# Modulated residual stack of gated FFNs, delta-rule, latent-attention and state-space mixers

A Trainium2 kernel in raw Bass, and a series of changes to it. Each change is traced through the code, then its result is given.

The kernel runs a fixed chain of layers over a residual `x` kept in SBUF: four gated FFNs, a mixer of gated delta rule and latent attention, and a state-space mixer, each behind a modulated RMS norm. SP streams weight units into the four slots of `raw`, Pool splits each unit into `whi` and `wlo`, and PE runs three passes per unit so that the products keep the low part. ACT does the activations, squares and high-part copies, while DVE does the elementwise work, the low parts and the residual updates, and two-slot buffers such as `tmp` and `sq` pass tiles between engines. The order comes from explicit counting semaphores: `raw_full`, `lo_done` and `unit_done` pace the weights, and further counts pace the tiles of each phase, several of them started above zero to admit the first uses. DVE also waits on its own instructions, through `own` on `dve_step` or through a named count, where a later instruction reuses a slot.

## The inputs

The reference program's inputs, by name, type and shape:

~~~text
x: float32 [1, 512, 1024]
c: float32 [1, 1024]
positions: int32 [1, 512]
ada_w: float32 [2, 1024, 9216]
ada_b: float32 [2, 9216]
norm_g: float32 [2, 3, 1024]
ffn_w1: float32 [2, 2, 1024, 2816]
ffn_w3: float32 [2, 2, 1024, 2816]
ffn_w2: float32 [2, 2, 2816, 1024]
ev_w_in: float32 [1, 1024, 2760]
gdn_conv_w: float32 [1, 4, 1536]
gdn_A_log: float32 [1, 4]
gdn_dt_bias: float32 [1, 4]
gdn_norm_g: float32 [1, 128]
mla_q_norm_g: float32 [1, 384]
mla_w_uq: float32 [1, 384, 4, 192]
mla_kv_norm_g: float32 [1, 256]
mla_w_ukv: float32 [1, 256, 4, 256]
ev_w_out: float32 [1, 1024, 1024]
ssd_w_in: float32 [1, 1024, 5152]
ssd_conv_w: float32 [1, 4, 3072]
ssd_conv_b: float32 [1, 3072]
ssd_A_log: float32 [1, 32]
ssd_dt_bias: float32 [1, 32]
ssd_D: float32 [1, 32]
ssd_norm_g: float32 [1, 2048]
ssd_w_out: float32 [1, 2048, 1024]
final_g: float32 [1024]
~~~

## The kernel

This version passes the check below. Parts that the changes do not touch are left out, as marked.

~~~python
from contextlib import ExitStack
import numpy as np
import concourse.bass as bass
from concourse import mybir
F32 = mybir.dt.float32
F32R = mybir.dt.float32r
BF16 = mybir.dt.bfloat16
I32 = mybir.dt.int32
U8 = mybir.dt.uint8
ALU = mybir.AluOpType
ACT = mybir.ActivationFunctionType
AX_X = mybir.AxisListType.X
P = 128
D = 1024
SEQ = 512
DEPTH = 2
D_FF = 2816
EPS = 1e-6
KT = D // P
FT = D_FF // P
CH = 128
NB = SEQ // CH
HEADS = 4
GDN_TILES = 3 * HEADS
EV_TILES = GDN_TILES + HEADS + 1 + 3 + 2 + 1
MLA_RANKS = (384, 256)
SSD_H = 32
SSD_G = 4
SSD_XT = 16
SSD_CONV = SSD_XT + 2 * SSD_G
OD_TILES = SSD_CONV + SSD_XT + 1
RAW, HL = 4, 2
BIG_NEG = -3.0e38
LEVELS = [1, 2, 4, 8, 16, 32, 64]
PI = float(np.float32(3.1415925))
ROUND = 12582912.0
# ... lines 37 to 39 left out
        ("ev_in", EV_TILES, 8), ("uq", 3, 6), ("ukv", 2, 8), ("ev_out", 8, 8),
        ("up1", 2 * FT, 8), ("down1", 16, 11), ("up2", 2 * FT, 8), ("down2", 16, 11),
        ("od_in", OD_TILES, 8), ("od_out", 16, 8),
        ("up3", 2 * FT, 8), ("down3", 16, 11)):
    PHASES[_name] = (_u, _n, _nk)
    _u += _n
ADA_COLS = 384
ADA_G = 3 * D // ADA_COLS
ADA_AT = {"down0": (8, 4), "down1": (24, 2), "down2": (32, 4)}
VEC, _c = {}, 0
for _name, _n in (("c", 8), ("ada_b", 144), ("norm_g", 48), ("final_g", 8), ("gconv", 48), ("gdn_g", 1),
                  ("q_g", 3), ("kv_g", 2), ("sconv", 96), ("sconv_b", 24), ("ssd_d", 16), ("ssd_g", 16),
                  ("g_alog", 4), ("g_dtb", 4), ("s_alog", 32), ("s_dtb", 32), ("inv_freq", 1)):
    VEC[_name] = _c
    _c += _n
NVEC = _c
Q0, K0, V0, Z0, QN0, QPE0, KN0, VM0, KPE, CQ0, VB0, MT0, AT0, ST = 0, 4, 8, 12, 16, 20, 22, 26, 30, 31, 31, 35, 39, 43
B0, C0, SZ0 = 16, 20, 24
MIDS = 44
class Tally:
    def __init__(self, sem, n=0):
        self.sem, self.n, self.k = sem, n, 0
    def inc(self, ins):
        ins.then_inc(self.sem, 1)
        self.n = self.n + 1
        self.k += 1
    def enter(self, i, per):
        self.base, self.per, self.k0 = self.n, per, self.k
        self.n = self.base + i * per
    def leave(self, count):
        assert self.k - self.k0 == self.per, (self.k - self.k0, self.per)
        self.n = self.base + count * self.per
def one(ap):
    return ap.rearrange("p a n -> p (a n)")
def build(nc, src, out, dbg):
    ctx = ExitStack()
    with ctx:
        def sb(name, shape, dt=F32):
            return ctx.enter_context(nc.sbuf_tensor(name, shape, dt))
        def sem(name):
            return ctx.enter_context(nc.semaphore(name))
        with nc.sbuf_tensor("h_f", [P, 16, SEQ], F32) as h_f:
            pass
        with nc.sbuf_tensor("ada_w_sb", [P, 2, KT, ADA_COLS], F32) as ada_sb:
# ... lines 84 to 86 left out
        with nc.sbuf_tensor("mid_f", [P, MIDS, SEQ], F32) as mid:
# ... lines 88 to 116 left out
        hstate = sb("hstate", [P, NB - 1, SEQ])
        epsc = sb("epsc", [P, 4])
        ps = [ctx.enter_context(nc.psum_tensor(f"bank{i}", [P, SEQ], F32)) for i in range(8)]
        const_in = sem("const_in"); x_in = sem("x_in"); stored = sem("stored"); dbg_out = sem("dbg_out")
        raw_full = [sem(f"raw_full{i}") for i in range(RAW)]
        hi_done = sem("weight_hi_done"); lo_done = sem("weight_lo_done")
        unit_done = sem("unit_done"); pool_turn = sem("pool_turn")
        ada_full = [sem("ada_full0"), sem("ada_full1")]
        ada_done = sem("ada_acc_done"); mod_sum = sem("mod_summed")
        consts = sem("consts_ready"); cact_done = sem("cact_done")
        x_ready = sem("x_ready"); sq_done = sem("sq_done"); ss_add = sem("ss_add"); ss_sum = sem("ss_summed")
        rstd_ready = sem("rstd_ready"); ln_ready = sem("ln_ready")
        ht_ready = sem("h_scaled"); hhi_done = sem("h_hi_done"); hlo_done = sem("h_lo_done")
# ... lines 130 to 133 left out
        S = {}
        def named(*names):
            for n in names:
                S[n] = sem(n)
# ... lines 138 to 150 left out
        def vcol(name, i=0):
            return vec[:, VEC[name] + i:VEC[name] + i + 1]
        block = ctx.enter_context(nc.Block())
        def used(u):
            return u + 1 + HL
        def x_at(n, m):
            return KT * n + m + 1
        def ss_at(n, m):
            return KT * n + m + 1 + 2
        def gd(name):
            i = ["beta", "g", "gc", "nbeta", "nbe", "ke", "egl", "ngc", "eg", "glast", "z", "t0", "t1", "t2", "t3",
                 "t4", "t5"].index(name)
            return small[:, i // 8, (i % 8) * 16:(i % 8) * 16 + 16]
        def sd(name):
            return small[:, ["dt", "da", "acs", "nacs", "de", "cd", "t0", "t1", "t2", "t3"].index(name), :]
        rows = gate_s[:, 0, :]
        gcrow = ssacc[0:HEADS, :]
        acrow = ssacc[0:SSD_H, :]
        acc_flat = ada_acc[:, :, :].rearrange("p a n -> p (a n)")[:, 0:SEQ]
        lvl_in = h_f[:, 12:16, :].rearrange("p a n -> p (a n)")[:, 0:2 * len(LEVELS) * P].bitcast(I32)
        def xde_at(q):
            return rstd[:, :] if q % 2 == 0 else acc_flat
        def hst(b):
            return hstate[:, b - 1, :]
        def chunk(b):
            return slice(b * CH, (b + 1) * CH)
        NQ = len(LEVELS) * HEADS
# ... lines 178 to 180 left out
        def pj_ready(t):
            u, v = PHASES["uq"][0], PHASES["ukv"][0]
            if t < 6:
                return (unit_done, used(u + t // 2)) if t % 2 else (S["pj_ps"], t // 2 + 1)
            if t < 10:
                return (unit_done, used(v)) if t == 9 else (S["pj_ps"], t - 6 + 4)
            return (unit_done, used(v + 1)) if t == 13 else (S["pj_ps"], t - 10 + 7)
        @block.sync
        def _(sp):
            def unit(u, w_ap, nk):
                u0, di = u
                s = u0 % RAW
                sp.wait_ge(lo_done, u0 + di + 1)
                sp.dma_start(raw[:, s, 0:nk * P], w_ap).then_inc(raw_full[s], 16)
            def run(name, w, f=None, extra=None):
                u0, n, nk = PHASES[name]
                n4 = n // 4 if n >= 8 else 0
                def at(j):
                    a = w[f] if f is not None else w
                    return a[bass.ds(j, 1), :, :].rearrange("a p n -> (a p) n")
# ... lines 201 to 208 left out
            def ada(g0, gi):
                sp.wait_ge(ada_done, g0 + gi + 1)
                sp.dma_start(ada_sb[:, g0 % 2, :, :],
                             src["ada"][bass.ds(g0 + gi, 1), :, :].rearrange("a p (k n) -> (a p) k n", k=KT)
                             ).then_inc(ada_full[g0 % 2], 16)
            def ada_extra(name):
                g0, per = ADA_AT[name]
                u0 = PHASES[name][0]
                def extra(i, j):
                    if j == 1:
                        sp.wait_ge(unit_done, used(u0 - 1))
                    if j in (1, 3):
                        h = per // 2
                        for q in range(h):
                            ada(g0 + (j // 2) * h + q, i * per)
                return extra
            for g in range(ADA_G):
                if g == ADA_G - 2:
                    for j in range(4):
                        u0, n, nk = PHASES["up0"]
                        sp.dma_start(raw[:, j, 0:nk * P], src["up"][0, j]).then_inc(raw_full[j], 16)
                ada(g, 0)
            u0, n, nk = PHASES["up0"]
# ... lines 232 to 248 left out
                sp.wait_ge(out_ready, kt + 1)
                sp.dma_start(out[kt], mid[:, kt, :]).then_inc(stored, 16)
            sp.wait_ge(stored, 16 * KT)
        @block.gpsimd
        def _(pool):
            pool.sem_inc(lo_done, RAW)
            def unit(u0, di, nk):
                s, h = u0 % RAW, u0 % HL
                pool.wait_ge(raw_full[s], (u0 // RAW + 1) * 16 + di * (16 // RAW))
                pool.wait_ge(unit_done, u0 + di + 1)
                pool.sem_inc(pool_turn, 1)
                pool.tensor_scalar(whi[:, h, 0:nk * P], raw[:, s, 0:nk * P], 1.0, None, ALU.mult).then_inc(hi_done, 1)
                pool.wait_ge(hi_done, u0 + di + 1)
                pool.tensor_tensor(wlo[:, h, 0:nk * P], raw[:, s, 0:nk * P], whi[:, h, 0:nk * P].bitcast(F32),
                                   ALU.subtract).then_inc(lo_done, 1)
            for name, (u0, n, nk) in PHASES.items():
                n4 = n // 4 if n >= 8 else 0
                if n4:
                    with pool.Fori(0, n4) as i:
                        for j in range(4):
                            unit(u0 + j, i * 4, nk)
                for j in range(4 * n4, n):
                    unit(u0 + j, 0, nk)
        @block.tensor
        def _(pe):
            mm = pe.matmul
            pe.sem_inc(unit_done, HL)
            pe.sem_inc(mod_sum, 2)
            pe.wait_ge(consts, 1)
            def split_ready(u0, di):
                pe.wait_ge(lo_done, u0 + di + 1 + RAW)
            def passes(bank, u0, k, hi, lo, start, stop, w_at=None):
                s = u0 % HL
                c = slice(k * P, (k + 1) * P) if w_at is None else w_at
                mm(bank, wlo[:, s, c], hi, start=start, stop=False)
                mm(bank, whi[:, s, c], lo, start=False, stop=False)
                return mm(bank, whi[:, s, c], hi, start=False, stop=stop)
            def ffn_up(f):
                u0, n, nk = PHASES[f"up{f}"]
                q0 = FT * f
                hl0 = KT * {0: 0, 1: 2, 2: 3, 3: 5}[f]
                def body(i, first):
                    for t in range(2):
                        pe.wait_ge(prod_done, q0 + i * 2 + t + 1)
                        for w in range(2):
                            uu = u0 + 2 * t + w
                            split_ready(uu, i * 4)
                            for k in range(KT):
                                if first and t == 0 and w == 0:
                                    pe.wait_ge(hlo_done, hl0 + k + 1)
                                last = passes(ps[2 * t + w][:, :], uu, k, h_hi[:, k, :], h_lo[:, k, :], k == 0, k == KT - 1)
                            last.then_inc(unit_done, 1)
                body(0, True)
                with pe.Fori(1, n // 4) as i:
                    body(i, False)
            def mod_group(g0, gi):
                pe.wait_ge(ada_done, g0 + gi + 1 + 2)
                for c in range(3):
                    last = mm(ps[6][:, bass.ds(3 * g0 + c + gi * 3, 1)],
                              ada_acc[:, g0 % 2, c * P:(c + 1) * P], ones[:, 0:1], start=True, stop=True)
                last.then_inc(mod_sum, 1)
            def ffn_down(f):
                name = f"down{f}"
                u0, n, nk = PHASES[name]
                nv = {0: 1, 1: 3, 2: 4, 3: 6}[f]
                def body(i, first):
                    for t in range(2):
                        pe.wait_ge(x_ready, x_at(nv, 0) + i * 2 + t - 2)
                        for w in range(2):
                            uu = u0 + 2 * t + w
                            split_ready(uu, i * 4)
                            if first and t == 0:
                                pe.wait_ge(midlo_done, FT * f + 11 * (w + 1))
                            for k in range(11):
                                kk = 11 * w + k
                                last = passes(ps[4 + t][:, :], uu, k, mid_hi[:, kk, :], mid_lo[:, kk, :], kk == 0, kk == 21)
                            last.then_inc(unit_done, 1)
                        if name in ADA_AT:
                            g0, per = ADA_AT[name]
                            for q in range(per // 2):
                                mod_group(g0 + t * (per // 2) + q, i * per)
                body(0, True)
                with pe.Fori(1, n // 4) as i:
                    body(i, False)
            def norm_sum(n):
                pe.wait_ge(ss_add, ss_at(n, KT - 1))
                mm(ps[7][:, :], ones[:, :], ssacc[:, :], start=True, stop=True).then_inc(ss_sum, 1)
# ... lines 336 to 342 left out
            def proj_tile(u0, j, di, bank, free, freed, hl0=None):
                pe.wait_ge(free, freed + di + 1)
                split_ready(u0 + j, di)
                for k in range(KT):
                    if hl0 is not None:
                        pe.wait_ge(hlo_done, hl0 + k + 1)
                    last = passes(ps[bank][:, :], u0 + j, k, h_hi[:, k, :], h_lo[:, k, :], k == 0, k == KT - 1)
                last.then_inc(unit_done, 1)
# ... lines 351 to 603 left out
            def ssd_L(h):
                if h >= 2:
                    pe.wait_ge(S["L_sb"], h - 1)
                mm(ps[h % 2][:, :], ident[0:32, h:h + 1].to_broadcast([32, P]), acrow, start=True, stop=False)
                mm(ps[h % 2][:, :], ident_b[:, :], neg_b[:, :].unsqueeze(1).to_broadcast([P, NB, P]), start=False, stop=True
                   ).then_inc(S["L_ps"], 1)
            def ssd_E(j):
                if j:
                    pe.wait_ge(S["E_sb"], j)
                for par in range(2):
                    last = mm(ps[2][64 * par:64 * par + 64, CH:SEQ], ident[0:SSD_H, 2 * j + par:2 * j + par + 1].to_broadcast([SSD_H, 64]),
                              acrow[:, CH:SEQ], start=True, stop=True)
                last.then_inc(S["E_ps"], 1)
            def ssd_states(g):
                for b in range(NB - 1):
                    q = 3 * g + b
                    pe.wait_ge(S["xde"], q + 1)
                    if q:
                        pe.wait_ge(S["st_up"], q)
                    mm(ps[3][:, :], mid[:, MIDS - 4 + b, g * P:(g + 1) * P], xde_at(q), start=True, stop=True
                       ).then_inc(S["st_ps"], 1)
# ... lines 625 to 652 left out
            for g in range(SSD_G):
                for t in range(4):
                    q = 4 * g + t
                    pe.wait_ge(S["ysq"], q + 1)
                    if t == 0 and g >= 2:
                        pe.wait_ge(S["yln"], g - 1)
                    mm(ps[6 + g % 2][:, :], ones[:, :], sq[:, q % 2, :], start=t == 0, stop=t == 3).then_inc(S["ysum"], 1)
            u0 = PHASES["od_out"][0]
            for m in range(KT):
                pe.wait_ge(x_ready, x_at(5, m) - 2)
                for w in range(2):
                    uu = u0 + 2 * m + w
                    split_ready(uu, 0)
                    for k in range(8):
                        kk = 8 * w + k
                        if m == 0:
                            pe.wait_ge(S["ylo"], kk + 1)
                        last = passes(ps[4 + m % 2][:, :], uu, k, mid_hi[:, kk, :], mid_lo[:, kk, :], kk == 0, kk == 15)
                    last.then_inc(unit_done, 1)
            norm_sum(5)
            ffn_up(3)
# ... lines 674 to 676 left out
        def _(act):
            fn = act.activation
            step = Tally(act_step)
            for d, a in ((vec[:, :], src["vec"]), (ident[:, :], src["ident"]), (ones[:, :], src["ones"]),
                         (tri[:, :], src["tri"]), (rot[:, :], src["rot"]), (qmask[:, :], src["qmask"]),
                         (tmp[:, 0, 0:P], src["neg"]), (tmp[:, 0, P:2 * P], src["pos_mask"]),
                         (lvl_in, src["lvl"])):
                act.dma_start(d, a).then_inc(const_in, 16)
            act.dma_start(pos[:, :], src["positions"].to_broadcast([P, SEQ])).then_inc(const_in, 16)
            for kt in range(KT):
                act.dma_start(x[:, kt, :], src["x"][kt]).then_inc(x_in, 16)
            act.wait_ge(const_in, 16 * 10)
            fn(cact[:, :], vec[:, VEC["c"]:VEC["c"] + KT], ACT.Silu).then_inc(cact_done, 1)
            act.wait_ge(x_in, 16 * KT)
            def squares(n, m, dm):
                act.wait_ge(x_ready, x_at(n, m) + dm)
                act.wait_ge(ss_add, KT * n + m + 1 + dm)
                fn(sq[:, m % 2, :], x[:, bass.ds(m + dm, 1), :].rearrange("p a n -> p (a n)"), ACT.Square
                   ).then_inc(sq_done, 1)
            def inv_root(dst, bank, n_mean, read, ready, count):
                fn(dst, bank, ACT.Ln, bias=epsc[:, 0:1], scale=1.0 / n_mean).then_inc(read, 1)
                act.wait_ge(read, count)
                fn(dst, dst, ACT.Exp, scale=-0.5).then_inc(ready, 1)
            def norm(n):
                act.wait_ge(ss_sum, n + 1)
                inv_root(rstd[:, :], ps[7][:, :], D, ln_ready, rstd_ready, n + 1)
                if n < 6:
                    for kt in range(KT):
                        act.wait_ge(ht_ready, KT * n + kt + 1)
                        fn(h_hi[:, kt, :], tmp[:, kt % 2, :], ACT.Identity,
                           bias=mod[:, 24 * n + kt:24 * n + kt + 1]).then_inc(hhi_done, 1)
            def ffn_up(f):
                u0, n, nk = PHASES[f"up{f}"]
                q0 = FT * f
                with act.Fori(0, n // 4) as i:
                    for t in range(2):
                        act.wait_ge(unit_done, used(u0 + 2 * t) + i * 4)
                        act.wait_ge(prod_done, q0 + t + 1 + i * 2)
                        fn(gate_s[:, t, :], ps[2 * t][:, :], ACT.Silu).then_inc(silu_done, 1)
                        act.wait_ge(prod_done, q0 + t + 3 + i * 2)
                        act.copy(one(mid_hi[:, bass.ds(i * 2 + t, 1), :]), tmp[:, t, :]).then_inc(midhi_done, 1)
            def ffn_down(nv):
                with act.Fori(0, KT // 2) as i:
                    for t in range(2):
                        squares(nv, t, i * 2)
            for m in range(KT):
                squares(0, m, 0)
            norm(0)
            ffn_up(0)
            ffn_down(1)
            norm(1)
            with act.Fori(0, 4) as i:
                for j in range(4):
                    t = mid[:, bass.ds(i * 4 + j, 1), :].rearrange("p a n -> p (a n)")
                    act.wait_ge(S["evin_free"], 4 + j + 1 + i * 4)
                    fn(t, t, ACT.Silu).then_inc(S["evsilu"], 1)
            for t in range(9):
                if t < 8:
                    act.wait_ge(S["evsilu"], t + 1)
                    if t >= 2:
                        act.wait_ge(S["l2sum"], t - 1)
                    fn(sq[:, t % 2, :], mid[:, t, :], ACT.Square).then_inc(S["l2sq"], 1)
                if t >= 1:
                    r = t - 1
# ... lines 741 to 745 left out
                    fn(tmp[:, r % 2, :], tmp[:, r % 2, :], ACT.Exp, scale=-0.5,
                       bias=epsc[:, 1:2] if r < HEADS else epsc[:, 2:3]).then_inc(S["l2r"], 1)
            act.wait_ge(S["evin_free"], 4 + EV_TILES)
            act.wait_ge(S["l2sum"], 8)
            for a, nt in enumerate((3, 2)):
                for t in range(nt):
                    q = 3 * a + t
                    if q >= 2:
                        act.wait_ge(S["rsum"], q - 1)
                    fn(sq[:, q % 2, :], mid[:, CQ0 + q, :], ACT.Square).then_inc(S["rsq"], 1)
                act.wait_ge(S["rsum"], 3 * a + nt)
                inv_root((rstd, ssacc)[a][:, :], ps[6][:, :], MLA_RANKS[a], S["rln"], S["rr"], a + 1)
            for q in range(5):
                act.wait_ge(S["rt"], q + 1)
                act.copy(h_hi[:, q, :], tmp[:, q % 2, :]).then_inc(S["rhi"], 1)
            act.wait_ge(S["ba_e"], 1)
            baT = small[:, 9, 0:32].rearrange("p (b n) -> p b n", n=8)
            fn(gd("t1").rearrange("p (b n) -> p b n", n=4), baT[:, :, 0:4], ACT.Exp, scale=-1.0).then_inc(S["gate_a"], 1)
            fn(gd("t2"), gd("t0"), ACT.Exp, scale=-1.0).then_inc(S["gate_a"], 1)
            fn(cols[:, 0:4], vec[:, VEC["g_alog"]:VEC["g_alog"] + 4], ACT.Exp).then_inc(S["gate_a"], 1)
            act.wait_ge(S["gcols"], 1)
            fn(gd("ke"), gd("t0"), ACT.Exp).then_inc(S["gate_a"], 1)
            fn(gd("egl"), gd("glast"), ACT.Exp).then_inc(S["gate_a"], 1)
            fn(gd("eg"), gd("gc"), ACT.Exp).then_inc(S["gate_a"], 1)
            act.wait_ge(S["gate_a"], 6)
# ... lines 771 to 786 left out
            for b in range(NB):
                act.wait_ge(S["vn_ps"], b + 1)
                if b:
                    act.wait_ge(S["o_ps"], b)
                act.copy(tmp[:, 1, :], ps[1][:, :]).then_inc(S["vn_sb"], 1)
                act.wait_ge(S["o_ps"], b + 1)
                act.copy(mid[:, V0:V0 + HEADS, chunk(b)], ps[3][:, :].rearrange("p (h n) -> p h n", h=HEADS)
                         ).then_inc(S["o_sb"], 1)
            act.wait_ge(S["o_sb"], NB)
            for h in range(HEADS + 1):
                if h < HEADS:
                    if h >= 2:
                        act.wait_ge(S["osum"], h - 1)
                    fn(sq[:, h % 2, :], mid[:, V0 + h, :], ACT.Square).then_inc(S["osq"], 1)
                    act.wait_ge(S["osum"], h + 1)
                    if h >= 2:
                        act.wait_ge(S["ot"], h - 1)
                    inv_root(gate_s[:, h % 2, :], ps[4 + h % 2][:, :], P, S["oln"], S["orr"], h + 1)
                if h >= 1:
                    act.wait_ge(S["ot"], h)
                    act.copy(h_hi[:, h - 1, :], tmp[:, (h - 1) % 2, :]).then_inc(S["ohi"], 1)
            for a in range(2):
                act.wait_ge(S["trig_d"], a + 1)
                fn(mid[:, 4 + a, :], mid[:, 2 + a, :], ACT.Sin).then_inc(S["trig_a"], 1)
            scale = float((128 + 64) ** -0.5)
            for q in range(len(att_seq) + 1):
# ... lines 813 to 820 left out
                if q >= 1:
# ... lines 822 to 825 left out
                    if r >= 2:
                        act.wait_ge(S["av_ps"], r - 1)
                    act.copy(mid[:, 2 + r % 2, 0:nk], ps[2 + r % 2][:, 0:nk]).then_inc(S["pt_sb"], 1)
                    if b == NB - 1:
                        act.wait_ge(S["av_ps"], NB * (h + 1))
                        act.copy(h_hi[:, 4 + h, :], ps[4 + h % 2][:, :]).then_inc(S["av_hi"], 1)
            for m in range(KT):
                squares(2, m, 0)
            norm(2)
            ffn_up(1)
            ffn_down(3)
            norm(3)
            ffn_up(2)
            ffn_down(4)
            norm(4)
            with act.Fori(0, 10) as i:
                for j in range(4):
                    t = mid[:, bass.ds(i * 4 + j, 1), :].rearrange("p a n -> p (a n)")
                    act.wait_ge(S["odin_free"], 4 + j + 1 + i * 4)
                    fn(t, t, ACT.Silu).then_inc(S["odsilu"], 1)
            act.wait_ge(S["dt_e"], 1)
            fn(sd("t2"), sd("t1"), ACT.Exp, scale=-1.0).then_inc(S["dt_a"], 1)
            fn(sd("t3")[:, 0:SSD_H], vec[:, VEC["s_alog"]:VEC["s_alog"] + SSD_H], ACT.Exp).then_inc(S["dt_a"], 1)
            act.wait_ge(S["acl_d"], 1)
            fn(sd("de"), sd("t1"), ACT.Exp).then_inc(S["acl_a"], 1)
            fn(sd("cd"), sd("t0"), ACT.Exp).then_inc(S["acl_a"], 1)
            for g in range(SSD_G):
                act.wait_ge(S["cb_ps"], g + 1)
                act.copy(mid[:, B0 + g, :], ps[2 + g % 2][:, :]).then_inc(S["cb_sb"], 1)
            def ssd_L(h):
                act.wait_ge(S["L_ps"], h + 1)
                if h >= 2:
                    act.wait_ge(S["G_sb"], h - 1)
                for b in range(NB):
                    c = SSD_H * b + h
                    last = fn(tmp[:, h % 2, chunk(b)], ps[h % 2][:, chunk(b)], ACT.Exp, bias=sd("nacs")[:, c:c + 1])
                last.then_inc(S["L_sb"], 1)
            def ssd_E(j):
                act.wait_ge(S["E_ps"], j + 1)
                if j:
                    act.wait_ge(S["y_done"], j)
                fn(sq[:, 0, CH:SEQ], ps[2][:, CH:SEQ], ACT.Exp).then_inc(S["E_sb"], 1)
            ssd_L(0)
            ssd_L(1)
            ssd_E(0)
            for j in range(1, SSD_XT):
                ssd_L(2 * j)
                ssd_L(2 * j + 1)
                ssd_E(j)
            act.wait_ge(S["y_done"], SSD_XT)
            for g in range(SSD_G + 1):
                if g < SSD_G:
                    for t in range(4):
                        q = 4 * g + t
                        if q >= 2:
                            act.wait_ge(S["ysum"], q - 1)
                        fn(sq[:, q % 2, :], mid[:, q, :], ACT.Square).then_inc(S["ysq"], 1)
                    act.wait_ge(S["ysum"], 4 * g + 4)
                    if g >= 2:
                        act.wait_ge(S["yt"], 4 * (g - 1))
                    inv_root(gate_s[:, g % 2, :], ps[6 + g % 2][:, :], 4 * P, S["yln"], S["yrr"], g + 1)
                if g >= 1:
                    for q in range(4 * g - 4, 4 * g):
                        act.wait_ge(S["yt"], q + 1)
                        act.copy(mid_hi[:, q, :], tmp[:, q % 2, :]).then_inc(S["yhi"], 1)
            for m in range(KT):
                squares(5, m, 0)
            norm(5)
            ffn_up(3)
            ffn_down(6)
            norm(6)
        @block.vector
        def _(dve):
            tt, ts, stt = dve.tensor_tensor, dve.tensor_scalar, dve.scalar_tensor_tensor
            step = Tally(dve_step)
            def own(ins):
                step.inc(ins)
                dve.wait_ge(step.sem, step.n)
            for sm, k in ((x_ready, KT), (ada_done, 2), (ss_add, 2), (prod_done, 2), (S["evin_free"], 4),
                          (S["odin_free"], 4)):
                dve.sem_inc(sm, k)
            dve.memset(epsc[:, 0:1], EPS)
            dve.memset(epsc[:, 1:2], float(-0.5 * np.log(128.0)))
            dve.memset(epsc[:, 2:3], 0.0)
            dve.wait_ge(const_in, 16 * 10)
            dve.tensor_copy(ident_b[:, :], ident[:, :])
            dve.tensor_copy(neg_b[:, :], tmp[:, 0, 0:P])
            dve.tensor_copy(pos_b[:, :], tmp[:, 0, P:2 * P])
            dve.tensor_copy(lvl[:, :, :].rearrange("p a n -> p (a n)"), lvl_in)
            own(dve.memset(ssacc[:, :], 0.0))
            dve.sem_inc(consts, 1)
            def add_square(n, m, dm):
                dve.wait_ge(sq_done, KT * n + m + 1 + dm)
                dve.wait_ge(ss_add, KT * n + m + 2 + dm)
                tt(ssacc[:, :], ssacc[:, :], sq[:, m % 2, :], ALU.add).then_inc(ss_add, 1)
            def ada_group(g0, gi):
                s = g0 % 2
                dve.wait_ge(ada_full[s], 16 * (g0 // 2 + 1) + gi * 8)
                dve.wait_ge(mod_sum, g0 + 1 + gi)
                acc = ada_acc[:, s, :]
                own(ts(acc, ada_sb[:, s, 0, :], cact[:, 0:1], None, ALU.mult))
                for k in range(1, KT):
                    ins = stt(out=acc, in0=ada_sb[:, s, k, :], scalar=cact[:, k:k + 1], in1=acc, op0=ALU.mult, op1=ALU.add)
                    if k < KT - 1:
                        own(ins)
                ins.then_inc(ada_done, 1)
            def take_mod(s, last):
                dve.wait_ge(mod_sum, ADA_G * (last + 1) + 2)
                c = slice(24 * s, 24 * s + 24)
                b0 = VEC["ada_b"] + 24 * s
                own(tt(mod[:, c], ps[6][:, c], vec[:, b0:b0 + 24], ALU.add))
                g0 = VEC["norm_g"] + KT * s
                own(stt(out=moda[:, KT * s:KT * s + KT], in0=mod[:, 24 * s + 8:24 * s + 16], scalar=1.0,
                        in1=vec[:, g0:g0 + KT], op0=ALU.add, op1=ALU.mult))
                if s not in (1, 4):
                    g = mod[:, 24 * s + 16:24 * s + 24]
                    own(ts(g, g, 0.5, None, ALU.mult))
            def residual(nv, bank, m, dm):
                xm = one(x[:, bass.ds(m + dm, 1), :])
                g0 = 24 * (nv - 1) + 16 + m
                stt(out=xm, in0=bank, scalar=mod[:, bass.ds(g0 + dm, 1)], in1=xm, op0=ALU.mult, op1=ALU.add
                    ).then_inc(x_ready, 1)
            def norm(n):
                dve.wait_ge(rstd_ready, n + 1)
                if n == 6:
                    for kt in range(KT):
                        stt(out=mid[:, kt, :], in0=x[:, kt, :], scalar=vcol("final_g", kt), in1=rstd[:, :],
                            op0=ALU.mult, op1=ALU.mult).then_inc(out_ready, 1)
                    return
                def low(kt):
                    dve.wait_ge(hhi_done, KT * n + kt + 1)
                    stt(out=h_lo[:, kt, :], in0=tmp[:, kt % 2, :], scalar=mod[:, 24 * n + kt:24 * n + kt + 1],
                        in1=h_hi[:, kt, :].bitcast(F32), op0=ALU.add, op1=ALU.subtract).then_inc(hlo_done, 1)
                for kt in range(KT):
                    if kt >= 2:
                        low(kt - 2)
                        dve.wait_ge(hlo_done, KT * n + kt - 1)
                    stt(out=tmp[:, kt % 2, :], in0=x[:, kt, :], scalar=moda[:, KT * n + kt:KT * n + kt + 1], in1=rstd[:, :],
                        op0=ALU.mult, op1=ALU.mult).then_inc(ht_ready, 1)
                low(KT - 2)
                low(KT - 1)
            def ffn_up(f):
                u0, n, nk = PHASES[f"up{f}"]
                q0 = FT * f
                with dve.Fori(0, n // 4) as i:
                    for t in range(2):
                        dve.wait_ge(silu_done, q0 + t + 1 + i * 2)
                        dve.wait_ge(unit_done, used(u0 + 2 * t + 1) + i * 4)
                        tt(tmp[:, t, :], gate_s[:, t, :], ps[2 * t + 1][:, :], ALU.mult).then_inc(prod_done, 1)
                        dve.wait_ge(midhi_done, q0 + t + 1 + i * 2)
                        k = bass.ds(i * 2 + t, 1)
                        tt(one(mid_lo[:, k, :]), tmp[:, t, :], one(mid_hi[:, k, :]).bitcast(F32), ALU.subtract
                           ).then_inc(midlo_done, 1)
                        dve.wait_ge(midlo_done, q0 + t + 1 + i * 2)
            def ffn_down(f):
                name = f"down{f}"
                u0 = PHASES[name][0]
                nv = {0: 1, 1: 3, 2: 4, 3: 6}[f]
                dve.wait_ge(ss_sum, nv)
                own(dve.memset(ssacc[:, :], 0.0))
                g0, per = ADA_AT.get(name, (0, 0))
                with dve.Fori(0, KT // 2) as i:
                    step.enter(i, per * (KT - 1))
                    for t in range(2):
                        for q in range(per // 2):
                            ada_group(g0 + t * (per // 2) + q, i * per)
                        dve.wait_ge(unit_done, used(u0 + 2 * t + 1) + i * 4)
                        residual(nv, ps[4 + t][:, :], t, i * 2)
                        add_square(nv, t, i * 2)
                    step.leave(KT // 2)
                made = {"down0": (1, 2), "down1": (3,), "down2": (4, 5)}.get(name, ())
                for s in made:
                    take_mod(s, made[-1])
            def conv(bank, t, tile, w, n_tiles, bias):
                def tap(j):
                    return vec[:, bass.ds(VEC[w] + j * n_tiles + tile, 1)]
                own(ts(t, bank, tap(3), None if bias is None else vec[:, bass.ds(VEC[bias] + tile, 1)],
                       ALU.mult, ALU.add) if bias is not None else ts(t, bank, tap(3), None, ALU.mult))
                for j in (2, 1, 0):
                    d = 3 - j
                    ins = stt(out=t[:, d:SEQ], in0=bank[:, 0:SEQ - d], scalar=tap(j), in1=t[:, d:SEQ],
                              op0=ALU.mult, op1=ALU.add)
                    if j:
                        own(ins)
                return ins
# ... lines 1011 to 1020 left out
                own(stt(out=dst, in0=c, scalar=2.0, in1=m, op0=ALU.mult, op1=ALU.add))
            for m in range(KT):
                add_square(0, m, 0)
            dve.wait_ge(cact_done, 1)
            for g in range(ADA_G):
                ada_group(g, 0)
            take_mod(0, 0)
            norm(0)
            ffn_up(0)
            ffn_down(0)
            norm(1)
            u0 = PHASES["ev_in"][0]
            with dve.Fori(0, 3) as i:
                step.enter(i, 12)
                for j in range(4):
                    dve.wait_ge(unit_done, used(u0 + j) + i * 4)
                    conv(ps[j][:, :], one(mid[:, bass.ds(i * 4 + j, 1), :]), i * 4 + j, "gconv", GDN_TILES, None
                         ).then_inc(S["evin_free"], 1)
                step.leave(3)
            for j in range(GDN_TILES, EV_TILES):
                dve.wait_ge(unit_done, used(u0 + j))
                if j < 16:
                    dst = mid[:, j, :]
# ... lines 1044 to 1053 left out
            def latent_low(q):
                dve.wait_ge(S["rhi"], q + 1)
                tt(h_lo[:, q, :], tmp[:, q % 2, :], h_hi[:, q, :].bitcast(F32), ALU.subtract).then_inc(S["rlo"], 1)
            dve.wait_ge(S["l2done"], 8)
            for q in range(5):
                dve.wait_ge(S["rr"], 1 if q < 3 else 2)
                if q >= 2:
                    latent_low(q - 2)
                    dve.wait_ge(S["rlo"], q - 1)
                gain = vcol("q_g", q) if q < 3 else vcol("kv_g", q - 3)
                stt(out=tmp[:, q % 2, :], in0=mid[:, CQ0 + q, :], scalar=gain, in1=(rstd if q < 3 else ssacc)[:, :],
                    op0=ALU.mult, op1=ALU.mult).then_inc(S["rt"], 1)
            latent_low(3)
            latent_low(4)
            dve.wait_ge(S["ba_t"], 1)
# ... lines 1069 to 1071 left out
            def g4(ap):
                return ap.rearrange("p (b n) -> p b n", n=HEADS)
            def per_head(ap, n=HEADS):
                return ap.unsqueeze(1).to_broadcast([P, NB, n])
# ... lines 1076 to 1119 left out
            def blocks(ap):
                return ap.rearrange("p (b n) -> p b n", b=NB)
# ... lines 1122 to 1162 left out
            def out_low(h):
                dve.wait_ge(S["ohi"], h + 1)
                tt(h_lo[:, h, :], tmp[:, h % 2, :], h_hi[:, h, :].bitcast(F32), ALU.subtract).then_inc(S["olo"], 1)
            for h in range(HEADS):
                dve.wait_ge(S["orr"], h + 1)
                own(stt(out=tmp[:, h % 2, :], in0=mid[:, V0 + h, :], scalar=vcol("gdn_g"), in1=gate_s[:, h % 2, :],
                        op0=ALU.mult, op1=ALU.mult))
                tt(tmp[:, h % 2, :], tmp[:, h % 2, :], mid[:, Z0 + h, :], ALU.mult).then_inc(S["ot"], 1)
                out_low(h)
                dve.wait_ge(S["olo"], h + 1)
            dve.wait_ge(S["o_ps"], NB)
            ang, k, r = mid[:, 0, :], mid[:, 1, :], None
            own(dve.tensor_copy(ang, pos[:, :]))
            own(ts(ang, ang, vcol("inv_freq"), None, ALU.mult))
            c1 = 6.28125
            c2 = 4059.0 / 2097152
# ... lines 1179 to 1188 left out
                ts(r, r, PI, -PI, ALU.min, ALU.max).then_inc(S["trig_d"], 1)
            sin, cos = mid[:, 4, :], mid[:, 5, :]
            dve.wait_ge(S["trig_a"], 2)
            for n in range(3):
                t = mid[:, (QPE0, QPE0 + 1, KPE)[n], :]
                dve.wait_ge(S["rot_ps"], n + 1)
                if n:
                    dve.wait_ge(S["rope"], n)
                own(tt(tmp[:, 0, :], ps[n][:, :], sin, ALU.mult))
                own(tt(t, t, cos, ALU.mult))
                tt(t, t, tmp[:, 0, :], ALU.add).then_inc(S["rope"], 1)
            scale = float((128 + 64) ** -0.5)
            for q in range(len(att_seq) + 1):
                if q < len(att_seq):
# ... lines 1203 to 1223 left out
            for m in range(KT):
                dve.wait_ge(unit_done, used(u0 + m))
                residual(2, ps[4 + m % 2][:, :], m, 0)
                add_square(2, m, 0)
# ... lines 1228 to 1249 left out
            def s32(ap):
                return ap.rearrange("p (b n) -> p b n", n=SSD_H)
# ... lines 1252 to 1260 left out
            def heads8(ap):
                return ap.rearrange("p (r n) -> p r n", r=8)
            def by_head(ap):
                return ap.unsqueeze(2).to_broadcast([P, 8, 64])
# ... lines 1265 to 1294 left out
            def ssd_G(h):
                dve.wait_ge(S["L_sb"], h + 1)
                if h >= 2:
                    dve.wait_ge(S["yd_ps"], h - 1)
                tt(gate_s[:, h % 2, :], tmp[:, h % 2, :], mid[:, B0 + h // 8, :], ALU.mult).then_inc(S["G_sb"], 1)
            for j in range(SSD_XT):
# ... lines 1301 to 1304 left out
                dve.wait_ge(S["yo_ps"], j + 1)
                dve.wait_ge(S["E_sb"], j + 1)
                off = slice(CH, SEQ)
                own(tt(sq[:, 1, off], ps[5][:, off], sq[:, 0, off], ALU.mult))
# ... lines 1309 to 1312 left out
            def y_low(q):
                dve.wait_ge(S["yhi"], q + 1)
                tt(mid_lo[:, q, :], tmp[:, q % 2, :], mid_hi[:, q, :].bitcast(F32), ALU.subtract).then_inc(S["ylo"], 1)
            dve.wait_ge(S["y_done"], SSD_XT)
            for q in range(16):
                dve.wait_ge(S["yrr"], q // 4 + 1)
                if q >= 2:
                    y_low(q - 2)
                    dve.wait_ge(S["ylo"], q - 1)
                stt(out=tmp[:, q % 2, :], in0=mid[:, q, :], scalar=vcol("ssd_g", q), in1=gate_s[:, (q // 4) % 2, :],
                    op0=ALU.mult, op1=ALU.mult).then_inc(S["yt"], 1)
            y_low(14)
            y_low(15)
            u0 = PHASES["od_out"][0]
            own(dve.memset(ssacc[:, :], 0.0))
            for m in range(KT):
                dve.wait_ge(unit_done, used(u0 + 2 * m + 1))
                residual(5, ps[4 + m % 2][:, :], m, 0)
                add_square(5, m, 0)
# ... lines 1332 to 1335 left out
def kernel(**inputs):
    import concourse.bacc as bacc
    from concourse.bass_utils import run_bass_kernel_spmd as run
    def tiles(w):
        k, m = w.shape
        return np.ascontiguousarray(w.reshape(k // P, P, m // P, P).transpose(2, 1, 0, 3)).reshape(m // P, P, k)
    def cols(v):
        return v.reshape(-1, P).T
    def everywhere(v):
        return np.broadcast_to(v.reshape(1, -1), (P, v.size))
# ... lines 1346 to 1383 left out
    arrays = {
# ... lines 1385 to 1387 left out
        "od_out": tiles(a["ssd_w_out"][0]).reshape(KT, P, 2, 8 * P).transpose(0, 2, 1, 3).reshape(16, P, 8 * P),
        "vec": vec, "ident": np.eye(P, dtype=f32), "ones": np.ones((P, P), f32),
        "tri": np.triu(np.ones((P, P), f32)), "rot": rot,
        "neg": np.where(i[None, :] >= i[:, None], 0.0, BIG_NEG).astype(f32),
        "pos_mask": np.where(i[None, :] < i[:, None], 0.0, -BIG_NEG).astype(f32),
        "qmask": np.where(i[None, :] // 64 <= i[:, None] // 64, 0.0, BIG_NEG).astype(f32),
        "lvl": np.stack(lvl, 1).astype(np.int32).reshape(P, -1),
    }
    nc = bacc.Bacc("TRN2", target_bir_lowering=False, num_devices=1, dynamic_dma_scratch_size=1024)
    arrays = {f"in_{k}": np.ascontiguousarray(v) for k, v in arrays.items()}
    src = {k[3:]: nc.dram_tensor(k, v.shape, mybir.dt.from_np(v.dtype), kind="ExternalInput").ap() for k, v in arrays.items()}
    out = nc.dram_tensor("out", (KT, P, SEQ), F32, kind="ExternalOutput").ap()
    build(nc, src, out, None)
# ... lines 1401 to 1403 left out
~~~

## The check

Each version is built for the chip and then run in the instruction-level simulator with its race detector on. The run must end, and the outputs must be finite and agree with the reference within bounds. A version can fail by a data race (a PSUM bank conflict among them), a semaphore race, a deadlock, NaN or inf, wrong values, a read of memory that it has not written, or a refusal by the build. The simulator fills memory that was never written with NaN and refuses most reads of bytes that still belong to an earlier tile.

## Change 1, to the kernel above

~~~diff
--- before.py
+++ after.py
@@ -167,7 +167,6 @@
         gcrow = ssacc[0:HEADS, :]
         acrow = ssacc[0:SSD_H, :]
         acc_flat = ada_acc[:, :, :].rearrange("p a n -> p (a n)")[:, 0:SEQ]
-        lvl_in = h_f[:, 12:16, :].rearrange("p a n -> p (a n)")[:, 0:2 * len(LEVELS) * P].bitcast(I32)
         def xde_at(q):
             return rstd[:, :] if q % 2 == 0 else acc_flat
         def hst(b):
@@ -680,7 +679,7 @@
             for d, a in ((vec[:, :], src["vec"]), (ident[:, :], src["ident"]), (ones[:, :], src["ones"]),
                          (tri[:, :], src["tri"]), (rot[:, :], src["rot"]), (qmask[:, :], src["qmask"]),
                          (tmp[:, 0, 0:P], src["neg"]), (tmp[:, 0, P:2 * P], src["pos_mask"]),
-                         (lvl_in, src["lvl"])):
+                         (lvl[:, :, :], src["lvl"])):
                 act.dma_start(d, a).then_inc(const_in, 16)
             act.dma_start(pos[:, :], src["positions"].to_broadcast([P, SEQ])).then_inc(const_in, 16)
             for kt in range(KT):
@@ -911,7 +910,6 @@
             dve.tensor_copy(ident_b[:, :], ident[:, :])
             dve.tensor_copy(neg_b[:, :], tmp[:, 0, 0:P])
             dve.tensor_copy(pos_b[:, :], tmp[:, 0, P:2 * P])
-            dve.tensor_copy(lvl[:, :, :].rearrange("p a n -> p (a n)"), lvl_in)
             own(dve.memset(ssacc[:, :], 0.0))
             dve.sem_inc(consts, 1)
             def add_square(n, m, dm):
@@ -929,8 +927,8 @@
                     if k < KT - 1:
                         own(ins)
                 ins.then_inc(ada_done, 1)
-            def take_mod(s, last):
-                dve.wait_ge(mod_sum, ADA_G * (last + 1) + 2)
+            def take_mod(s):
+                dve.wait_ge(mod_sum, ADA_G * (s + 1) + 2)
                 c = slice(24 * s, 24 * s + 24)
                 b0 = VEC["ada_b"] + 24 * s
                 own(tt(mod[:, c], ps[6][:, c], vec[:, b0:b0 + 24], ALU.add))
@@ -993,9 +991,8 @@
                         residual(nv, ps[4 + t][:, :], t, i * 2)
                         add_square(nv, t, i * 2)
                     step.leave(KT // 2)
-                made = {"down0": (1, 2), "down1": (3,), "down2": (4, 5)}.get(name, ())
-                for s in made:
-                    take_mod(s, made[-1])
+                for s in {"down0": (1, 2), "down1": (3,), "down2": (4, 5)}.get(name, ()):
+                    take_mod(s)
             def conv(bank, t, tile, w, n_tiles, bias):
                 def tap(j):
                     return vec[:, bass.ds(VEC[w] + j * n_tiles + tile, 1)]
@@ -1024,7 +1021,7 @@
             dve.wait_ge(cact_done, 1)
             for g in range(ADA_G):
                 ada_group(g, 0)
-            take_mod(0, 0)
+            take_mod(0)
             norm(0)
             ffn_up(0)
             ffn_down(0)
@@ -1391,7 +1388,7 @@
         "neg": np.where(i[None, :] >= i[:, None], 0.0, BIG_NEG).astype(f32),
         "pos_mask": np.where(i[None, :] < i[:, None], 0.0, -BIG_NEG).astype(f32),
         "qmask": np.where(i[None, :] // 64 <= i[:, None] // 64, 0.0, BIG_NEG).astype(f32),
-        "lvl": np.stack(lvl, 1).astype(np.int32).reshape(P, -1),
+        "lvl": np.stack(lvl, 1).astype(np.uint8),
     }
     nc = bacc.Bacc("TRN2", target_bir_lowering=False, num_devices=1, dynamic_dma_scratch_size=1024)
     arrays = {f"in_{k}": np.ascontiguousarray(v) for k, v in arrays.items()}
~~~

The change loads `lvl` straight from DRAM as uint8, without the `lvl_in` staging and copy, and makes `take_mod(s)` wait for `mod_sum` of its own group set instead of the last one made. Two things are to be checked: whether `lvl` has fully landed with matching type and shape before its first reader, and whether no PE write to `ps[6]` can overlap the read in `take_mod`.

The DMA into `lvl[:, :, :]` is one of nine in ACT's loop, and `pos` makes ten. Each adds 16 to `const_in`, so `dve.wait_ge(const_in, 16 * 10)` passes only with all ten landed, and the host array keeps 14 x 128 values per partition. This place does not decide.

`mod_sum` starts at 2, and each `mod_group` adds 1 on its third matmul into `ps[6]`. `down0` makes groups 8 to 23, so the count ends at 26, while `take_mod(1)` waits for 8 * 2 + 2 = 18.

Before it, DVE's `ada_group` for group 23 waited for 24, which covers groups 0 to 21. PE issues groups 22 and 23 after the last `last.then_inc(unit_done, 1)` of `down0`, so the `unit_done` wait misses them too. Their writes of columns 66 to 71 of `ps[6]` are unordered with the read of columns 24 to 47. The Trainium skill's PSUM page has two engines collide on one bank and quadrant whatever the bytes. `take_mod(4)` after `down2` repeats the fault later.

Verdict: it fails with a data race.

Result: the version failed with a data race.

~~~text
PsumBankConflict: PSUM bank conflict (core 0): DVE READ(bank6) and the earlier PE WRITE(bank6) both use PSUM bank 6, partitions 0-31, and nothing orders them: the earlier instruction is PE instruction #1657 and engine DVE is only synchronized with PE instructions through #1651. Two engines may not access one 2048-byte PSUM bank within the same 32-partition quadrant at the same time, reads included and whether or not their bytes overlap (here partitions 0-127 on PE and 0-127 on DVE): the bank is one single-ported RAM per partition and the hardware does not arbitrate. On trn2 the NEFF runs to completion and NRT reports TRAINIUM_NC_ERROR_TYPE_PSUM_COLLISION (NRT_EXEC_COMPLETED_WITH_ERR, code 1004), a colliding read can return corrupted data and a colliding Activation or DVE write is mostly dropped; measured for every pairing of a PE write, an Activation read or write and a DVE read or write in one block, clean across quadrants and across banks. Order the two with a semaphore wait, or put them on different banks. (neuron-cc's scheduler fences such pairs, in a pass concourse does not run; Tile serializes the accesses to each PSUM bank.)
[cut]
~~~

## Change 2, to the kernel above

~~~diff
--- before.py
+++ after.py
@@ -1059,7 +1059,6 @@
                 dve.wait_ge(S["rr"], 1 if q < 3 else 2)
                 if q >= 2:
                     latent_low(q - 2)
-                    dve.wait_ge(S["rlo"], q - 1)
                 gain = vcol("q_g", q) if q < 3 else vcol("kv_g", q - 3)
                 stt(out=tmp[:, q % 2, :], in0=mid[:, CQ0 + q, :], scalar=gain, in1=(rstd if q < 3 else ssacc)[:, :],
                     op0=ALU.mult, op1=ALU.mult).then_inc(S["rt"], 1)
~~~

The change removes the Vector engine's wait on `S["rlo"]` between `latent_low(q - 2)` and the next write of `tmp[:, q % 2, :]`. Two things are to be checked: whether the read of `tmp` in `latent_low(q - 2)` is ordered before the `stt` that overwrites that slot, and whether ACT's copy of the slot into `h_hi` is finished by then through `S["rhi"]`.

`latent_low(q - 2)` is a `tt` that reads `tmp[:, q % 2, :]`, since q - 2 and q have the same parity, and its completion adds 1 to `S["rlo"]`. The next DVE instruction is the `stt` with `out=tmp[:, q % 2, :]`, and at q = 2 no wait stands between the two. The waits in front, `S["rr"]` at 1 and `S["rhi"]` at 1, vouch for this loop only through the `stt` of q = 0, because ACT's copy 0 waits for `S["rt"]` at 1. The read by `latent_low(0)` has nothing that orders it before the overwrite of slot 0.

ACT's side closes. `act.copy(h_hi[:, q, :], tmp[:, q % 2, :])` adds to `S["rhi"]` on completion, and `latent_low(q - 2)` waits for q - 1, so ACT has left the slot.

The race is therefore DVE against itself on `tmp` slot 0. The Trainium skill's VectorE page measures a same-engine hazard for reads after writes; this is a write after a read, and the rule broken is the race detector's.

Verdict: it fails with a data race.

Result: the version failed with a data race.

~~~text
RaceCondition: Single-core race (core 0)
WRITE(tmp) without proper synchronization with prior op READ(tmp) which is DVE instruction #379, but this WRITE is only synchronized with DVE instructions through #377.
Prior Instruction I-8812 : DVE TensorTensor wait:S[rhi]>=1 out=[dt.float32r@h_lo_set:[[4096, 128], [1, 512]]] in=[dt.float32@tmp_set:[[1024, 128], [1, 512]], dt.float32@h_hi_set:[[4096, 128], [1, 512]]] op=AluOpType.subtract  update:S[rlo]++1
[cut]
~~~

## Change 3, to the kernel above

~~~diff
--- before.py
+++ after.py
@@ -167,7 +167,6 @@
         gcrow = ssacc[0:HEADS, :]
         acrow = ssacc[0:SSD_H, :]
         acc_flat = ada_acc[:, :, :].rearrange("p a n -> p (a n)")[:, 0:SEQ]
-        lvl_in = h_f[:, 12:16, :].rearrange("p a n -> p (a n)")[:, 0:2 * len(LEVELS) * P].bitcast(I32)
         def xde_at(q):
             return rstd[:, :] if q % 2 == 0 else acc_flat
         def hst(b):
@@ -680,7 +679,7 @@
             for d, a in ((vec[:, :], src["vec"]), (ident[:, :], src["ident"]), (ones[:, :], src["ones"]),
                          (tri[:, :], src["tri"]), (rot[:, :], src["rot"]), (qmask[:, :], src["qmask"]),
                          (tmp[:, 0, 0:P], src["neg"]), (tmp[:, 0, P:2 * P], src["pos_mask"]),
-                         (lvl_in, src["lvl"])):
+                         (lvl[:, :, :], src["lvl"])):
                 act.dma_start(d, a).then_inc(const_in, 16)
             act.dma_start(pos[:, :], src["positions"].to_broadcast([P, SEQ])).then_inc(const_in, 16)
             for kt in range(KT):
@@ -911,7 +910,6 @@
             dve.tensor_copy(ident_b[:, :], ident[:, :])
             dve.tensor_copy(neg_b[:, :], tmp[:, 0, 0:P])
             dve.tensor_copy(pos_b[:, :], tmp[:, 0, P:2 * P])
-            dve.tensor_copy(lvl[:, :, :].rearrange("p a n -> p (a n)"), lvl_in)
             own(dve.memset(ssacc[:, :], 0.0))
             dve.sem_inc(consts, 1)
             def add_square(n, m, dm):
@@ -1169,7 +1167,6 @@
                         op0=ALU.mult, op1=ALU.mult))
                 tt(tmp[:, h % 2, :], tmp[:, h % 2, :], mid[:, Z0 + h, :], ALU.mult).then_inc(S["ot"], 1)
                 out_low(h)
-                dve.wait_ge(S["olo"], h + 1)
             dve.wait_ge(S["o_ps"], NB)
             ang, k, r = mid[:, 0, :], mid[:, 1, :], None
             own(dve.tensor_copy(ang, pos[:, :]))
@@ -1391,7 +1388,7 @@
         "neg": np.where(i[None, :] >= i[:, None], 0.0, BIG_NEG).astype(f32),
         "pos_mask": np.where(i[None, :] < i[:, None], 0.0, -BIG_NEG).astype(f32),
         "qmask": np.where(i[None, :] // 64 <= i[:, None] // 64, 0.0, BIG_NEG).astype(f32),
-        "lvl": np.stack(lvl, 1).astype(np.int32).reshape(P, -1),
+        "lvl": np.stack(lvl, 1).astype(np.uint8),
     }
     nc = bacc.Bacc("TRN2", target_bir_lowering=False, num_devices=1, dynamic_dma_scratch_size=1024)
     arrays = {f"in_{k}": np.ascontiguousarray(v) for k, v in arrays.items()}
~~~

The change loads `lvl` directly as uint8, without `lvl_in`, and removes the wait on `S["olo"]` after `out_low(h)`. Two things are to be checked: whether `lvl` has landed with matching type and shape before its first reader, and whether each read of `tmp[:, h % 2, :]` in `out_low` is ordered before the later write of that slot.

The `lvl` DMA is one of ten that add 16 to `const_in`. DVE and ACT both wait for 160, the full count, before they use the constants, and PE waits for `consts`, which DVE raises after its wait. Pool's printed block works on `raw`, `whi` and `wlo`. The removed copy turned an `I32` view into `lvl`; the host now supplies `np.uint8`, the file's `U8`, with axes (p, a, n) whose flattening is the former row of 14 x 128 values.

`out_low(h)` reads `tmp[:, h % 2, :]`, and the slot is next written by the `stt` of h + 2. Between them the `stt` of h + 1 runs under `own`, which waits on `dve_step` for its completion. The Trainium skill's PSUM page states that the VectorE queue is strict FIFO, so that count lies behind `out_low(h)`. After h = 3, `own(dve.tensor_copy(ang, pos[:, :]))` waits likewise on `dve_step` before any later DVE write of `tmp`, and ACT's next instruction waits for `S["trig_d"]`, which DVE raises after that. `S["olo"]` is still incremented.

Verdict: it passes the check.

Result: the version passed the check.

## Change 4, to the kernel above

~~~diff
--- before.py
+++ after.py
@@ -43,6 +43,14 @@
         ("up3", 2 * FT, 8), ("down3", 16, 11)):
     PHASES[_name] = (_u, _n, _nk)
     _u += _n
+HI_AT, _a, _p = {}, 0, 0
+for _name, (_u, _n, _nk) in PHASES.items():
+    if _name[:2] in ("up", "do"):
+        HI_AT[_name] = (_a, None)
+        _a += _n
+    else:
+        HI_AT[_name] = (None, _p)
+        _p += _n
 ADA_COLS = 384
 ADA_G = 3 * D // ADA_COLS
 ADA_AT = {"down0": (8, 4), "down1": (24, 2), "down2": (32, 4)}
@@ -120,7 +128,7 @@
         const_in = sem("const_in"); x_in = sem("x_in"); stored = sem("stored"); dbg_out = sem("dbg_out")
         raw_full = [sem(f"raw_full{i}") for i in range(RAW)]
         hi_done = sem("weight_hi_done"); lo_done = sem("weight_lo_done")
-        unit_done = sem("unit_done"); pool_turn = sem("pool_turn")
+        unit_done = sem("unit_done"); act_hi = sem("act_weight_hi")
         ada_full = [sem("ada_full0"), sem("ada_full1")]
         ada_done = sem("ada_acc_done"); mod_sum = sem("mod_summed")
         consts = sem("consts_ready"); cact_done = sem("cact_done")
@@ -252,23 +260,29 @@
         @block.gpsimd
         def _(pool):
             pool.sem_inc(lo_done, RAW)
-            def unit(u0, di, nk):
+            def unit(u0, di, nk, a0, p0):
                 s, h = u0 % RAW, u0 % HL
-                pool.wait_ge(raw_full[s], (u0 // RAW + 1) * 16 + di * (16 // RAW))
-                pool.wait_ge(unit_done, u0 + di + 1)
-                pool.sem_inc(pool_turn, 1)
-                pool.tensor_scalar(whi[:, h, 0:nk * P], raw[:, s, 0:nk * P], 1.0, None, ALU.mult).then_inc(hi_done, 1)
-                pool.wait_ge(hi_done, u0 + di + 1)
+                if a0 is None:
+                    pool.wait_ge(raw_full[s], (u0 // RAW + 1) * 16 + di * (16 // RAW))
+                    pool.wait_ge(unit_done, u0 + di + 1)
+                    pool.tensor_tensor(whi[:, h, 0:nk * P], raw[:, s, 0:nk * P], ones[:, 0:1].to_broadcast([P, nk * P]),
+                                       ALU.mult).then_inc(hi_done, 1)
+                    pool.wait_ge(hi_done, p0 + di + 1)
+                else:
+                    pool.wait_ge(act_hi, a0 + di + 1)
                 pool.tensor_tensor(wlo[:, h, 0:nk * P], raw[:, s, 0:nk * P], whi[:, h, 0:nk * P].bitcast(F32),
                                    ALU.subtract).then_inc(lo_done, 1)
             for name, (u0, n, nk) in PHASES.items():
                 n4 = n // 4 if n >= 8 else 0
+                a0, p0 = HI_AT[name]
+                def at(j, di):
+                    unit(u0 + j, di, nk, None if a0 is None else a0 + j, None if p0 is None else p0 + j)
                 if n4:
                     with pool.Fori(0, n4) as i:
                         for j in range(4):
-                            unit(u0 + j, i * 4, nk)
+                            at(j, i * 4)
                 for j in range(4 * n4, n):
-                    unit(u0 + j, 0, nk)
+                    at(j, 0)
         @block.tensor
         def _(pe):
             mm = pe.matmul
@@ -705,25 +719,52 @@
                         act.wait_ge(ht_ready, KT * n + kt + 1)
                         fn(h_hi[:, kt, :], tmp[:, kt % 2, :], ACT.Identity,
                            bias=mod[:, 24 * n + kt:24 * n + kt + 1]).then_inc(hhi_done, 1)
+            def weight_hi(name, j, di=0):
+                u0, n, nk = PHASES[name]
+                s = (u0 + j) % RAW
+                act.wait_ge(raw_full[s], ((u0 + j) // RAW + 1) * 16 + di * (16 // RAW))
+                act.wait_ge(unit_done, u0 + j + di + 1)
+                act.copy(whi[:, (u0 + j) % HL, 0:nk * P], raw[:, s, 0:nk * P]).then_inc(act_hi, 1)
             def ffn_up(f):
-                u0, n, nk = PHASES[f"up{f}"]
+                name = f"up{f}"
+                u0, n, nk = PHASES[name]
                 q0 = FT * f
-                with act.Fori(0, n // 4) as i:
+                def body(i, ahead):
                     for t in range(2):
+                        ahead(i, t, 0)
                         act.wait_ge(unit_done, used(u0 + 2 * t) + i * 4)
                         act.wait_ge(prod_done, q0 + t + 1 + i * 2)
                         fn(gate_s[:, t, :], ps[2 * t][:, :], ACT.Silu).then_inc(silu_done, 1)
+                        ahead(i, t, 1)
                         act.wait_ge(prod_done, q0 + t + 3 + i * 2)
                         act.copy(one(mid_hi[:, bass.ds(i * 2 + t, 1), :]), tmp[:, t, :]).then_inc(midhi_done, 1)
-            def ffn_down(nv):
-                with act.Fori(0, KT // 2) as i:
+                with act.Fori(0, n // 4 - 1) as i:
+                    body(i, lambda i, t, w: weight_hi(name, 2 * t + w + 2, i * 4))
+                last = n // 4 - 1
+                body(last, lambda i, t, w: weight_hi(name, n - 2 + w) if t == 0 else weight_hi(f"down{f}", w))
+            def first_hi(following, w):
+                if following:
+                    weight_hi(following, w)
+            def ffn_down(f, nv, following):
+                name = f"down{f}"
+                with act.Fori(0, KT // 2 - 1) as i:
                     for t in range(2):
+                        weight_hi(name, 2 * t + 2, i * 4)
+                        weight_hi(name, 2 * t + 3, i * 4)
                         squares(nv, t, i * 2)
+                weight_hi(name, 14)
+                weight_hi(name, 15)
+                squares(nv, KT - 2, 0)
+                first_hi(following, 0)
+                squares(nv, KT - 1, 0)
+                first_hi(following, 1)
             for m in range(KT):
                 squares(0, m, 0)
+            first_hi("up0", 0)
+            first_hi("up0", 1)
             norm(0)
             ffn_up(0)
-            ffn_down(1)
+            ffn_down(0, 1, None)
             norm(1)
             with act.Fori(0, 4) as i:
                 for j in range(4):
@@ -830,13 +871,16 @@
                         act.wait_ge(S["av_ps"], NB * (h + 1))
                         act.copy(h_hi[:, 4 + h, :], ps[4 + h % 2][:, :]).then_inc(S["av_hi"], 1)
             for m in range(KT):
+                if m == KT - 1:
+                    first_hi("up1", 0)
                 squares(2, m, 0)
+            first_hi("up1", 1)
             norm(2)
             ffn_up(1)
-            ffn_down(3)
+            ffn_down(1, 3, "up2")
             norm(3)
             ffn_up(2)
-            ffn_down(4)
+            ffn_down(2, 4, None)
             norm(4)
             with act.Fori(0, 10) as i:
                 for j in range(4):
@@ -889,10 +933,13 @@
                         act.wait_ge(S["yt"], q + 1)
                         act.copy(mid_hi[:, q, :], tmp[:, q % 2, :]).then_inc(S["yhi"], 1)
             for m in range(KT):
+                if m == KT - 1:
+                    first_hi("up3", 0)
                 squares(5, m, 0)
+            first_hi("up3", 1)
             norm(5)
             ffn_up(3)
-            ffn_down(6)
+            ffn_down(3, 6, None)
             norm(6)
         @block.vector
         def _(dve):
~~~

The change moves the `whi` copies of the up and down phases from Pool to ACT through `weight_hi`, and makes Pool's remaining copies a multiply by `ones`. Two things are to be checked: whether every wait in `weight_hi` can be met at its place in ACT's program order, and whether the `act_hi` and `hi_done` counts from `HI_AT` match each unit's `whi` slot.

For unit u, `weight_hi` waits for `raw_full` and for `unit_done` >= u + 1: with PE's initial 2, units through u - 2. At tile k, `ffn_up` and `ffn_down` copy units 2k + 2 and 2k + 3, so they wait for PE's units 2k and 2k + 1, whose copies ACT issued one tile earlier or in `first_hi`. PE's own bank waits, on `prod_done` and `x_ready`, reach back to tile k - 2. SP's load of unit u waits for `lo_done` of unit u - 4, and its ADA loads for groups that DVE forms ahead of its need for tile k's `squares`. `first_hi` can stand before the last `squares` of a phase, since that `squares` itself waits, through `x_ready`, for a residual that needs unit u - 1. Every wait points backwards in ACT's order.

ACT copies 2 + 10 x 4 + 2 = 44 up units, then 2 + 3 x 4 + 2 = 16 down units, in unit order, matching the `a0` starts. `hi_done` counts the rest, with `p0` at 0, 23, 26, 28, 36 and 77. Slot u % 2 of `whi` is rewritten only after unit u - 2, and PE's `lo_done` wait follows Pool's `act_hi` wait. `ones` has landed because Pool's `unit_done` wait lies behind PE's `consts` wait.

Verdict: it passes the check.

Result: the version passed the check.

## Change 5, on top of change 3

~~~diff
--- before.py
+++ after.py
@@ -1167,6 +1167,7 @@
                         op0=ALU.mult, op1=ALU.mult))
                 tt(tmp[:, h % 2, :], tmp[:, h % 2, :], mid[:, Z0 + h, :], ALU.mult).then_inc(S["ot"], 1)
                 out_low(h)
+                dve.wait_ge(S["olo"], h + 1)
             dve.wait_ge(S["o_ps"], NB)
             ang, k, r = mid[:, 0, :], mid[:, 1, :], None
             own(dve.tensor_copy(ang, pos[:, :]))
@@ -1189,8 +1190,6 @@
             for n in range(3):
                 t = mid[:, (QPE0, QPE0 + 1, KPE)[n], :]
                 dve.wait_ge(S["rot_ps"], n + 1)
-                if n:
-                    dve.wait_ge(S["rope"], n)
                 own(tt(tmp[:, 0, :], ps[n][:, :], sin, ALU.mult))
                 own(tt(t, t, cos, ALU.mult))
                 tt(t, t, tmp[:, 0, :], ALU.add).then_inc(S["rope"], 1)
@@ -1315,7 +1314,6 @@
                 dve.wait_ge(S["yrr"], q // 4 + 1)
                 if q >= 2:
                     y_low(q - 2)
-                    dve.wait_ge(S["ylo"], q - 1)
                 stt(out=tmp[:, q % 2, :], in0=mid[:, q, :], scalar=vcol("ssd_g", q), in1=gate_s[:, (q // 4) % 2, :],
                     op0=ALU.mult, op1=ALU.mult).then_inc(S["yt"], 1)
             y_low(14)
~~~

The change restores the wait on `S["olo"]` and removes the Vector engine's waits on `S["rope"]` in the rotary loop and on `S["ylo"]` after `y_low(q - 2)`. Two things are to be checked: whether the last read of `tmp[:, 0, :]` in one rotary step is ordered before the next step's write, and whether `y_low(q - 2)` has read `tmp[:, q % 2, :]` before the `stt` overwrites it.

In the rotary loop each step writes `tmp[:, 0, :]` under `own`, multiplies `t` under `own`, and ends with `tt(t, t, tmp[:, 0, :], ALU.add)`, whose completion is marked only by `S["rope"]`. The next step begins with `dve.wait_ge(S["rot_ps"], n + 1)`, PE's count for bank `ps[n]`, and then writes `tmp[:, 0, :]`. The `own` wait of that write comes after it, and the last earlier one covers the multiply by `cos`, which precedes the add. At n = 1 the write of slot 0 has nothing that orders it after the add's read at n = 0.

`y_low(q - 2)` reads `tmp[:, q % 2, :]`, and the `stt` that overwrites the slot follows with no wait; `S["yhi"]` at q - 1 covers ACT's copy, not this read. That is a second fault of the same kind, from q = 2 on. The rotary loop stands earlier in DVE's program, so its race is met first, on `tmp` slot 0. Both are writes after reads on one engine: the broken rule is the race detector's.

Verdict: it fails with a data race.

Result: the version failed with a data race.

~~~text
RaceCondition: Single-core race (core 0)
WRITE(tmp) without proper synchronization with prior op READ(tmp) which is DVE instruction #603, but this WRITE is only synchronized with DVE instructions through #602.
Prior Instruction I-9236 : DVE TensorTensor wait:S[dve_step]>=286 out=[dt.float32@mid_f_set+10240:[[22528, 128], [1, 512]]] in=[dt.float32@mid_f_set+10240:[[22528, 128], [1, 512]], dt.float32@tmp_set:[[1024, 128], [1, 512]]] op=AluOpType.add  update:S[rope]++1
Current Instruction I-9238 : DVE TensorTensor wait:S[rot_ps]>=2 out=[dt.float32@tmp_set:[[1024, 128], [1, 512]]] in=[dt.float32@bank1_set:[[512, 128], [1, 512]], dt.float32@mid_f_set+2048:[[22528, 128], [1, 512]]] op=AluOpType.mult  update:S[dve_step]++1
~~~
